# Two-layer transformer trunk with forgetting attention, sliding-window attention and convolutional feed-forward

A Trainium2 kernel in raw Bass, and a series of changes to it. Each change is traced through the code, then its result is given.

Weights stream through four `raw` slots in numbered units. The sync engine loads a unit, `act` writes its rounded high part to `whi`, the vector engine writes the remainder to `wlo`, and the tensor engine multiplies both parts into PSUM. `w_land`, `hi_ready`, `lo_ready` and `unit_done` count these four stages, and outside the up loop act, the vector engine and the tensor engine walk the same lists of steps. In the down projection six pairs of units per column half, kinds `s` and `t`, use seven block products in place of eight. For these the engines form weight sums in `tsum`, split into `thi` and `tlo`, and activation sums through `xf`, `xc` and `xs`.

## The inputs

The reference program's inputs, by name, type and shape:

~~~text
x: float32 [1, 256, 2048]
attn_norm: float32 [2, 2048]
ffn_norm: float32 [2, 2048]
fox_w_in: float32 [1, 2048, 6160]
fox_f_bias: float32 [1, 16]
fox_q_norm: float32 [1, 128]
fox_k_norm: float32 [1, 128]
fox_w_out: float32 [1, 2048, 2048]
swa_w_in: float32 [1, 2048, 2560]
swa_q_norm: float32 [1, 64]
swa_k_norm: float32 [1, 64]
swa_sinks: float32 [1, 32]
swa_w_out: float32 [1, 2048, 2048]
ffn_w_up: float32 [2, 2048, 11264]
ffn_conv_w: float32 [2, 3, 5632]
ffn_conv_b: float32 [2, 5632]
ffn_w_down: float32 [2, 5632, 2048]
~~~

## The kernel

This version passes the check below. Parts that the changes do not touch are left out, as marked.

~~~python
from contextlib import ExitStack
import numpy as np
import concourse.bass as bass
from concourse import mybir
F32 = mybir.dt.float32
F32R = mybir.dt.float32r
ACT = mybir.ActivationFunctionType
ALU = mybir.AluOpType
AX_X = mybir.AxisListType.X
P = 128
D = 2048
T = 256
TT = T // P
KT = D // P
FF = 11 * D // 4
FT = FF // P
LAYERS = 2
EPS = 1e-6
FOX_H, FOX_D = 16, 128
FOX_GROUPS = FOX_H // 4
SWA_H, SWA_KV, SWA_D = 32, 4, 64
SWA_GROUPS = SWA_H // 4
CHUNK = 64
NEG = -1e30
WARM = 11
FILL = 4
RAW = 4
UNIT = 1024
GROUP4 = 8
DOWN_UNITS = FT // 2
UP_GROUPS = FF // 512
OUT_UNITS = KT * D // UNIT
U_FOX = 0
F_AT = 8
U_FOX_OUT = U_FOX + 24 * FOX_GROUPS + 2
U_FFN = [U_FOX_OUT + OUT_UNITS, 0]
U_SWA = U_FFN[0] + 2 * GROUP4 * UP_GROUPS + 4 * DOWN_UNITS
SWA_CHUNKS = 5
U_SWA_OUT = U_SWA + 8 * SWA_CHUNKS
U_FFN[1] = U_SWA_OUT + OUT_UNITS
U_END = U_FFN[1] + 2 * GROUP4 * UP_GROUPS + 4 * DOWN_UNITS
SEVEN = 6
SEVEN_K = [2 * s for s in range(SEVEN)]
PLAIN_K = [k for k in range(DOWN_UNITS) if k not in SEVEN_K]
def down_order():
    order, left = [], [list(PLAIN_K), list(PLAIN_K)]
    def plain(c, n):
        for _ in range(n):
            k = left[c].pop(0)
            order.extend((("d", 2 * c, k), ("d", 2 * c + 1, k)))
    def seven(c, s):
        order.extend((("s", c, SEVEN_K[s]), ("t", c, SEVEN_K[s])))
    def rest(c, n):
        ks = [left[c].pop(0) for _ in range(n)]
        order.extend([("d", 2 * c, k) for k in ks] + [("d", 2 * c + 1, k) for k in ks])
    plain(0, 8)
    for s in range(SEVEN):
        seven(0, s)
        if s < SEVEN - 1:
            plain(0, 1)
    rest(0, len(left[0]))
    rest(1, 2)
    for s in range(SEVEN):
        seven(1, s)
        plain(1, 1)
    rest(1, len(left[1]))
    assert len(order) == 4 * DOWN_UNITS
    return order
DOWN_ORDER = down_order()
FIRST_OF = [min(i for i, s in enumerate(DOWN_ORDER) if s[:2] == ("d", g)) for g in range(4)]
LAST_OF = [max(i for i, s in enumerate(DOWN_ORDER) if s[:2] == ("d", g)) for g in range(4)]
LAST_SEVEN = [max(i for i, s in enumerate(DOWN_ORDER) if s[:2] == ("t", c)) for c in range(2)]
# ... lines 73 to 89 left out
def trunk(nc, x, attn_norm, ffn_norm, fox_w_in, fox_f_bias, fox_q_norm, fox_k_norm, fox_w_out,
# ... lines 91 to 94 left out
    c_rows = nc.dram_tensor("c_rows", (FOX_H, T), F32, kind="Internal").ap()
    with ExitStack() as ctx:
        def sem(name):
            return ctx.enter_context(nc.semaphore(name))
# ... lines 99 to 143 left out
        def rg(name, shape, dt=F32):
            size = int(np.prod(shape[1:])) * 4
            size += -size % 32
            inr[0] += size
            assert inr[0] <= region + FT * 2 * T * 4
            return sb(name, shape, dt, at=inr[0] - size)
# ... lines 150 to 202 left out
        ps = ctx.enter_context(nc.psum_tensor("ps", [P, 8, 512], F32))
# ... lines 204 to 294 left out
        a_gh = sem("a_gh")
        v_glo = sem("v_glo")
        p_half = sem("p_half")
        v_out = sem("v_out")
        v_xf = sem("v_xf")
        v_xc = sem("v_xc")
        a_xh = sem("a_xh")
        v_xs = sem("v_xs")
        v_t = sem("v_t")
        a_th = sem("a_th")
        v_tl = sem("v_tl")
        a_ev = sem("a_ev")
        v_e = sem("v_e")
        def rows(w, k0, kk, c0, cc):
            return w[k0 * P:(k0 + kk) * P, c0:c0 + cc].rearrange("(k p) c -> p k c", p=P)
        fox_in, swa_in = fox_w_in[0], swa_w_in[0]
        fox_cols = [0, D, 2 * D]
        F0 = 3 * D + FOX_H - P
        OUT_EARLY = 4
        SWA_OUT_EARLY = 12
        FOX_ORDER = [(g, j) for g in range(4) for j in range(8)]
        SWA_ORDER = [(g, j) for js in ((0, 1, 2, 3, 4), (5,), (6, 7)) for g in (0, 1) for j in js] + FOX_ORDER[16:]
        def fox_unit(i):
            return U_FOX + (i if i < F_AT else i + 2)
        def x_after(n, g):
            return 4 * (n - 1) + g + 1
        def fox_plan():
            steps = []
            for p in range(FOX_GROUPS + 1):
                h, a, m = 4 * p, 4 * (p - 1), 2 * p
                front = {7: [("sq", m), ("rd", m), ("qn", m)], 15: [("sq", m + 1), ("rd", m + 1), ("qn", m + 1)]}
                new = {7: [("ln", m)],
                       9 if p == 0 else 10: [("qt", 2 * m), ("qe", 2 * m)],
                       15: [("ln", m + 1)],
                       16: [("bm", p)],
                       17: [(kind, 2 * m + e) for kind in ("qt", "qe") for e in (2, 3)],
                       18: [("S", h), ("S", h + 1), ("mx", h), ("mx", h + 1)],
                       19: [("ex", h), ("ex", h + 1)],
                       20: [("S", h + 2), ("S", h + 3), ("pn", h), ("pn", h + 1), ("mx", h + 2), ("mx", h + 3)],
                       21: [("ex", h + 2), ("ex", h + 3)],
                       22: [("pn", h + 2), ("pn", h + 3)],
                       23: [("PT", h), ("PT", h + 1), ("evac_f", p)]}
                new[10] = new.get(10, []) + [("qt", 2 * m + 1), ("qe", 2 * m + 1)]
                if p:
                    new[10] = [(kind, 2 * m + e) for kind in ("qt", "qe") for e in (0, 1)]
                old = {1: [("PT", a + 2), ("PT", a + 3), ("PV", a), ("PV", a + 1), ("oh", a), ("oh", a + 1)],
                       3: [("PV", a + 2), ("PV", a + 3), ("oh", a + 2), ("oh", a + 3)]}
                first = {0: [("xt", 0, 1), ("prep", 0, 3), ("ss", 0, 2)], 1: [("xt", 0, 2), ("ss", 0, 3)], 3: [("xt", 0, 3)],
                         4: [("tab", 0)], 5: [("sum", 0)], 6: [("rcol", 0)],
                         7: [("unit", U_FOX + F_AT, "f", 0, 0), ("unit", U_FOX + F_AT + 1, "f", 0, 1)],
                         8: [("gain", 0), ("stats", 0)], 10: [("f1", 0)], 11: [("f2", 0)], 12: [("send", 0)], 14: [("spread", 0)]}
                for i in range(24 if p < FOX_GROUPS else OUT_EARLY):
                    if p < FOX_GROUPS:
                        steps += front.get(i, [])
                        steps.append(("unit", fox_unit(24 * p + i), "QKV"[i // 8], p, i % 8))
                        steps += new.get(i, [])
# ... lines 351 to 387 left out
        def border_steps(units, n, last):
            steps, waiting = [], None
            for u, kind, g, j in units:
                if j == last:
                    steps.append(("res", n, g, u))
                steps.append(("unit", u, kind, g, j))
                if n <= 3 and waiting is not None:
                    steps += [("xt", n, waiting), ("prep", n, waiting)]
                    waiting = None
                if n <= 3 and j == last:
                    steps.append(("ss", n, g))
                    waiting = g
            return steps
        def out_plan(base, first, n):
            order = FOX_ORDER if n == 1 else SWA_ORDER
            return border_steps([(base + i, "o") + order[i] for i in range(first, OUT_UNITS)], n, 7)
        def down_plan(layer):
            base, n, steps = U_FFN[layer] + 16 * UP_GROUPS, 2 * layer + 2, []
            for i, (kind, g, k) in enumerate(DOWN_ORDER):
                u = base + i
                steps += {1: [("xf", layer)], 4: [("xc", layer)], 7: [("xs", layer)]}.get(i, [])
                for c in range(2):
                    at = i - LAST_SEVEN[c]
                    if at in (1, 2):
                        steps.append(("ev", n, c, at - 1, base + LAST_SEVEN[c]))
                if i in LAST_OF:
                    steps.append(("res", n, g, u))
                steps.append(("unit", u, kind, g, k))
                if n == 2:
                    if i in LAST_OF:
# ... lines 418 to 423 left out
            return steps
        def seven_no(layer, c, k):
            return 2 * SEVEN * layer + SEVEN * c + SEVEN_K.index(k)
        def seven_kind(u):
            for layer in range(LAYERS):
                i = u - U_FFN[layer] - 16 * UP_GROUPS
                if 0 <= i < 4 * DOWN_UNITS and DOWN_ORDER[i][0] != "d":
                    return DOWN_ORDER[i][0], seven_no(layer, *DOWN_ORDER[i][1:])
            return None, None
        def head_bank(h):
            return 4 + h % 2
        def qt_bank(n):
            return 6 if n % 2 and n > 1 else 7
        def pt_bank(n):
            return 6 + n % 2
        def key_start(c):
            return (0, 0, CHUNK, 2 * CHUNK)[c]
        def stats_bank(n):
            return 5 if n == 0 else 7
        def stats_no(n):
            return (1, 2, 0, 3)[n]
        def group_bank(kind, g):
            if kind in "QKV":
                return 2 * ((3 * g + "QKV".index(kind)) % 2)
            if kind == "s":
                return (2, 0, 2, 6)[g]
            return 6 if kind == "o" and g == 3 else 2 * (g % 2)
        def swa_tile(c):
            return 4 if c == 0 else 8
        def xt_banks(n, g):
            return (4, 6, 2, 4)[g] if n == 0 else 4
        def proj_banks(u):
            return 6
        def q_chunks(m):
            return qc[:, m % 2, :, :, :]
        def out_half(m, h):
            return oT[:, 2 * m:2 * m + 2, h, :].rearrange("p f (c t) -> p f c t", c=4)
        def out_acc(m):
            return ps[:, 7, :].rearrange("p (c f t) -> p f c t", c=4, f=2)
        GAIN = (0, 2, 1, 3)
        block = ctx.enter_context(nc.Block())
        @block.sync
        def _(sp):
            def load(u, src, slot):
                n = src.shape[1]
                if not isinstance(u, int) or u >= RAW:
                    sp.wait_ge(lo_ready, u - RAW + 1)
                sp.dma_start(raw[slot][:, :].rearrange("p (k c) -> p k c", k=n), src)\
                    .then_inc(w_land[slot], 16)
            def fox_load(p, i):
                u = fox_unit(24 * p + i)
                load(u, rows(fox_in, 2 * (i % 8), 2, fox_cols[i // 8] + 512 * p, 512), u % RAW)
# ... lines 476 to 536 left out
        def _(act):
            cs = lambda name: consts[:, col[name][0]:col[name][1]]
            act.preload_act_table_set("natural_log_exp_and_others")
            act.dma_start(ident[:, :], cs("ident")).then_inc(i_land, 16)
            act.dma_start(grow[:, 0:2, :], attn_norm.rearrange("l (k p) -> k l p", p=P)).then_inc(g_land, 16)
            def conv_hi(u, slot):
                act.wait_ge(w_land[slot], 16 * (u // RAW + 1))
                if u >= RAW:
                    act.wait_ge(unit_done, u - RAW + 1)
                kind, m = seven_kind(u)
                if kind == "t":
                    act.activation(whi[slot][:, 512:1024], raw[slot][:, 512:1024], ACT.Copy).then_inc(hi_ready, 1)
                    act.wait_ge(v_t, 4 * m + 4)
                    if m:
                        act.wait_ge(v_tl, m)
                    act.activation(thi[:, :, :], tsum[:, :, :], ACT.Copy).then_inc(a_th, 1)
                    return
                act.activation(whi[slot][:, :], raw[slot][:, :], ACT.Copy).then_inc(hi_ready, 1)
            def conv_hi_loop(layer, first, step, i, j):
                u0 = first + j
                act.wait_ge(w_land[u0 % RAW], (step // RAW * 16) * i + 16 * (u0 // RAW + 1))
                act.wait_ge(up_hi, step * i + (step * UP_GROUPS * layer + j + 1))
                act.activation(whi[u0 % RAW][:, :], raw[u0 % RAW][:, :], ACT.Copy).then_inc(hi_ready, 1)
            def square_x(n, g):
                c = slice(512 * g, 512 * g + 512)
# ... lines 562 to 572 left out
            def prep(n, g, part=range(4)):
                for q in part:
                    k = 4 * g + q
                    if q % 2 == 0:
                        act.wait_ge(p_xt, 8 * n + k // 2 + 1)
                    act.activation(hs[:, k, 0, :], ps[:, xt_banks(n, g) + q // 2, T * (q % 2):T * (q % 2) + T], ACT.Copy,
                                   scale=gains[:, GAIN[n], k:k + 1]).then_inc(a_hh, 1)
            def stats(n):
                b = stats_bank(n)
                act.wait_ge(p_ss, stats_no(n))
                act.activation(rln[:, :], ps[:, b, 0:T], ACT.Ln, bias=eps[:, 0:1], scale=1.0 / D).then_inc(a_rln, 1)
                act.wait_ge(a_rln, stats_no(n))
                act.activation(rbc[:, :], rln[:, :], ACT.Exp, scale=-0.5).then_inc(a_r, 1)
            def step(s):
# ... lines 587 to 596 left out
                elif kind == "ev":
                    if s[3] == 0:
                        act.wait_ge(unit_done, s[4] + 1)
                        act.wait_ge(v_tl, SEVEN * (2 * (n // 2 - 1) + s[2] + 1))
                        act.activation(tsum[:, 0, :], ps[:, 6, :], ACT.Copy).then_inc(a_ev, 1)
                elif kind == "xs":
                    act.wait_ge(v_xc, 4 * n + 4)
                    act.activation(xs[:, :, :, 0, :], xc[:, :, 0:3, :], ACT.Copy)
                    act.activation(gs[:, 0:SEVEN, 0, 0, P:T], xc[:, :, 3, :], ACT.Copy).then_inc(a_xh, 1)
                elif kind == "rcol":
                    act.wait_ge(v_ss, n + 1)
# ... lines 608 to 610 left out
                elif kind == "f1":
                    act.wait_ge(unit_done, U_FOX + F_AT + 2)
                    act.wait_ge(f_land, 4 * 16)
                    act.activation(fe[96:128, :], ps[0:32, 6, 0:T], ACT.Copy)
                    act.activation(fz[96:128, :], ps[96:128, 6, 0:T], ACT.Copy).then_inc(a_fz, 1)
                elif kind == "f2":
                    act.wait_ge(v_f, 7)
                    act.activation(fe[96:128, :], fm[96:128, :], ACT.Exp, scale=-1.0).then_inc(a_f, 1)
                    act.wait_ge(a_f, 1)
# ... lines 620 to 644 left out
                    if n:
                        act.wait_ge(f_qn, n)
                    act.activation(rh[:, :], lnh[:, :], ACT.Exp, scale=-0.5).then_inc(f_rk, 1)
                elif kind == "qe":
                    p, m, e = n // 4, n // 2, n % 2
                    act.wait_ge(f_qt, n + 1)
                    act.wait_ge(v_gain, 1)
                    if p:
                        act.wait_ge(p_s, 4 * p)
                    act.activation((kT if m % 2 else qT)[:, 2 * e:2 * e + 2, :], ps[:, qt_bank(n), :].rearrange("p (h t) -> p h t", h=2),
                                   ACT.Copy, scale=(kg if m % 2 else qg)[:, 0:1]).then_inc(f_qe, 1)
                elif kind == "evac_f":
                    act.wait_ge(unit_done, fox_unit(24 * n + 23) + 1)
                    if n:
                        act.wait_ge(p_pv, 4 * n)
                    b = group_bank("V", n)
                    for t in range(TT):
                        last = act.activation(vt[:, t, :], ps[:, b + t, :], ACT.Copy, scale=rcol[:, t:t + 1])
                    last.then_inc(f_v, 1)
# ... lines 664 to 682 left out
                elif kind == "wqe":
# ... lines 684 to 691 left out
                    else:
                        for g in (2 * n - 2, 2 * n - 1):
                            if g >= 2:
                                act.wait_ge(s_s, g - 1)
                            act.activation(q_chunks(g).rearrange("p c f t -> p f c t"),
                                           ps[:, group_bank("W", n) + g % 2, :].rearrange("p (f c t) -> p f c t", f=2, t=CHUNK),
                                           ACT.Copy).then_inc(w_qe, 1)
                elif kind == "wv":
                    act.wait_ge(unit_done, U_SWA + 8)
                    act.wait_ge(a_rc, 2)
                    act.wait_ge(w_qn, 1)
                    for t in range(TT):
                        act.activation(vb[:, 2 * t, :, :],
                                       ps[:, t, T:2 * T].rearrange("p (h d) -> p h d", d=SWA_D),
                                       ACT.Copy, scale=rcol[:, t:t + 1]).then_inc(a_vw, 1)
                    act.wait_ge(a_vw, 2)
                    act.activation(vb[0:CHUNK, 1, :, :], vb[CHUNK:P, 0, :, :], ACT.Copy)
                    act.activation(vb[CHUNK:P, 1, :, :], vb[0:CHUNK, 2, :, :],
                                   ACT.Copy).then_inc(a_v, 1)
                elif kind == "ex":
                    act.wait_ge(v_nm, n + 1)
                    if n >= 4:
                        act.wait_ge(p_pt, n - 3)
                    r = n % 4
                    act.activation(pr[:, r, 0:P], sc[:, n % 2, 0:P], ACT.Exp, bias=nm[:, r, 0:1], accum_out=ls[:, r, 0:1])
                    act.activation(pr[:, r, P:3 * P], sc[:, n % 2, P:3 * P], ACT.Exp, bias=nm[:, r, 1:2],
                                   accum_out=ls[:, r, 1:2]).then_inc(a_ex, 1)
                elif kind == "PT":
                    act.wait_ge(p_pt, n + 1)
                    if n >= 4:
                        act.wait_ge(p_pv, n - 3)
                    act.activation(pT[:, n % 4, :], ps[:, pt_bank(n), 0:3 * P], ACT.Copy).then_inc(a_pt, 1)
                elif kind == "oh":
                    act.wait_ge(p_pv, n + 1)
                    act.activation(oT[:, n, 0, :], ps[:, head_bank(n), 0:T], ACT.Copy).then_inc(a_oh, 1)
                elif kind == "ex2":
                    r = n % 4
                    act.wait_ge(s_nm, n // 2 + 1)
                    act.wait_ge(g_zero, 1)
                    if n >= 4:
                        act.wait_ge(s_pt, n - 3)
# ... lines 733 to 739 left out
                elif kind == "PT2":
# ... lines 741 to 743 left out
                    act.activation(pTs[:, n % 2, :, :], ps[:, 6, :].rearrange("p (e r) -> p e r", e=4),
                                   ACT.Copy).then_inc(s_ptc, 1)
                elif kind == "oh2":
                    act.wait_ge(s_pv, n + 1)
                    act.activation(out_half(n, 0), out_acc(n), ACT.Copy).then_inc(s_oh, 1)
            def ffn(layer):
                base, it0 = U_FFN[layer], UP_GROUPS * layer
                def up_group(i, first):
                    for j in range(16):
                        conv_hi_loop(layer, base + RAW, 16, i, j)
                        if first and j == 0:
                            prep(2 * layer + 1, 3)
                        if first and j == 3:
                            stats(2 * layer + 1)
                            act.preload_act_table_set("silu_and_others")
                        if j == 7:
                            act.wait_ge(unit_done, 16 * i + (base + 8))
                            act.wait_ge(v_tap, 3 * i + (3 * it0 + 1))
                            act.activation(gbuf[:, :, 2:T + 2], ps[:, 0:4, 0:T], ACT.Copy).then_inc(a_g, 1)
                        if j == 11:
                            act.wait_ge(v_tap, 3 * i + (3 * it0 + 4))
                            act.activation(ybuf[:, :, :], ybuf[:, :, :], ACT.Silu).then_inc(a_silu, 1)
                        if j == 15:
                            act.wait_ge(unit_done, 16 * i + (base + 16))
                            act.wait_ge(v_glo, i + (it0 + 1))
                            act.activation(hf[:, :, :], ps[:, 4:8, 0:T], ACT.Copy).then_inc(a_u, 1)
                            act.wait_ge(v_gu, i + (it0 + 1))
                            act.activation(gs[:, i, :, 0, :], hf[:, :, :], ACT.Copy).then_inc(a_gh, 1)
                up_group(0, True)
                with act.Fori(1, UP_GROUPS) as i:
                    up_group(i, False)
                act.preload_act_table_set("natural_log_exp_and_others")
                for s in down_plan(layer):
                    step(s)
# ... lines 778 to 787 left out
            prep(0, 2)
            for s in fox_plan() + out_plan(U_FOX_OUT, OUT_EARLY, 1):
                step(s)
            ffn(0)
            for s in swa_plan() + out_plan(U_SWA_OUT, SWA_OUT_EARLY, 3):
                step(s)
            ffn(1)
        @block.gpsimd
        def _(pool):
            pool.wait_ge(unit_done, U_SWA)
            pool.memset(prs[:, :, 0:2, CHUNK:P], 0.0).then_inc(g_zero, 1)
        @block.vector
        def _(dve):
            tt = dve.tensor_tensor
            def conv_lo(u):
                slot = u % RAW
                dve.wait_ge(hi_ready, u + 1)
                if U_FOX + F_AT <= u < U_FOX + F_AT + 2:
                    cols = lambda buf, c: buf[slot][:, :].rearrange("p (k c) -> p k c", c=P)[:, :, c:c + FOX_H]
                    tt(cols(whi, FOX_H), cols(raw, P - FOX_H), cols(whi, P - FOX_H).bitcast(F32), ALU.subtract).then_inc(lo_ready, 1)
                    return
                kind, m = seven_kind(u)
                if kind == "s":
                    seven_sums(u, m)
                if kind == "t":
                    half = slice(512, 1024)
                    tt(wlo[slot][:, half], raw[slot][:, half], whi[slot][:, half].bitcast(F32), ALU.subtract).then_inc(lo_ready, 1)
                    dve.wait_ge(a_th, m + 1)
                    tt(tlo[:, :, :], tsum[:, :, :], thi[:, :, :].bitcast(F32), ALU.subtract).then_inc(v_tl, 1)
                    return
                tt(wlo[slot][:, :], raw[slot][:, :], whi[slot][:, :].bitcast(F32), ALU.subtract).then_inc(lo_ready, 1)
            def seven_sums(u, m):
                first, second = raw[u % RAW], raw[(u + 1) % RAW]
                b11, b21 = first[:, 0:512], first[:, 512:1024]
                b12, b22 = second[:, 0:512], second[:, 512:1024]
                dve.wait_ge(w_land[u % RAW], 16 * (u // RAW + 1))
                dve.wait_ge(w_land[(u + 1) % RAW], 16 * ((u + 1) // RAW + 1))
                if m:
                    dve.wait_ge(v_tl, m)
                    dve.wait_ge(v_e, 7 * (m // SEVEN))
                tt(tsum[:, 0, :], b11, b12, ALU.add).then_inc(v_t, 1)
                tt(tsum[:, 1, :], b12, b22, ALU.add).then_inc(v_t, 1)
                dve.wait_ge(v_t, 4 * m + 1)
                tt(tsum[:, 2, :], tsum[:, 0, :], b22, ALU.add).then_inc(v_t, 1)
                dve.wait_ge(v_t, 4 * m + 3)
                tt(tsum[:, 3, :], tsum[:, 2, :], b21, ALU.add).then_inc(v_t, 1)
            def seven_out(n, c, part, u):
                e0, q = 7 * (2 * (n // 2 - 1) + c), lambda b: ps[:, b, :]
                c1, c2 = (slice(512 * g, 512 * g + 512) for g in (2 * c, 2 * c + 1))
                if part == 0:
                    dve.wait_ge(unit_done, u + 1)
                    dve.wait_ge(a_ev, e0 // 7 + 1)
                    tt(tsum[:, 0, :], tsum[:, 0, :], q(4), ALU.subtract).then_inc(v_e, 1)
                    tt(xk[:, 0, c1], xk[:, 0, c1], q(4), ALU.add).then_inc(v_e, 1)
                    dve.wait_ge(v_e, e0 + 1)
                    tt(tsum[:, 1, :], tsum[:, 0, :], q(5), ALU.add).then_inc(v_e, 1)
                    tt(xk[:, 1, c1], xk[:, 1, c1], q(7), ALU.add).then_inc(v_e, 1)
                else:
                    dve.wait_ge(v_e, e0 + 3)
                    tt(xk[:, :, c2], xk[:, :, c2], tsum[:, 1:2, :].to_broadcast([P, TT, 512]), ALU.add).then_inc(v_e, 1)
                    dve.wait_ge(v_e, e0 + 4)
                    tt(xk[:, 1, c1], xk[:, 1, c1], tsum[:, 0, :], ALU.subtract).then_inc(v_e, 1)
                    dve.wait_ge(v_e, e0 + 5)
                    tt(xk[:, 1, c2], xk[:, 1, c2], q(7), ALU.subtract).then_inc(v_e, 1)
            def conv_lo_loop(first, step_, i, j):
                u0 = first + j
                slot = u0 % RAW
                dve.wait_ge(hi_ready, step_ * i + (u0 + 1))
                dve.wait_ge(unit_done, step_ * i + (u0 - RAW + 1))
                tt(wlo[slot][:, :], raw[slot][:, :], whi[slot][:, :].bitcast(F32), ALU.subtract).then_inc(lo_ready, 1)
            def residual(n, g, u):
                b = group_bank(("o", "d", "s", "d")[n - 1], g)
                c = slice(512 * g, 512 * g + 512)
                if n % 2 == 0:
                    dve.wait_ge(v_e, 7 * (2 * (n // 2 - 1) + g // 2 + 1))
                if n == 4 and g == 3:
                    for t in range(TT):
                        dve.wait_ge(p_half if t == 0 else unit_done, 1 if t == 0 else u + 1)
                        tt(xk[:, t, c], xk[:, t, c], ps[:, b + t, :], ALU.add).then_inc(v_out, 1)
                else:
                    dve.wait_ge(unit_done, u + 1)
                    tt(xk[:, :, c], xk[:, :, c], ps[:, b:b + 2, :], ALU.add).then_inc(v_x, 1)
            def prep(n, g, part=range(4)):
                for q in part:
# ... lines 872 to 877 left out
            def step(s):
# ... lines 879 to 886 left out
                elif kind == "xf":
                    dve.wait_ge(unit_done, U_FFN[n] + 16 * UP_GROUPS)
                    dve.wait_ge(v_glo, UP_GROUPS * (n + 1) + 1)
                    part = lambda h: gs[:, 0:SEVEN, 0:2, h, :].bitcast(F32)
                    tt(xf[:, :, :, :], part(0), part(1), ALU.add).then_inc(v_xf, 1)
                elif kind == "xc":
                    a11, a21, a12, a22 = (xf[:, :, f, t * P:t * P + P] for f in range(2) for t in range(TT))
# ... lines 894 to 901 left out
                elif kind == "xs":
                    dve.wait_ge(a_xh, n + 1)
                    tt(xs[:, :, :, 1, :], xc[:, :, 0:3, :], xs[:, :, :, 0, :].bitcast(F32), ALU.subtract)
                    tt(gs[:, 0:SEVEN, 0, 1, P:T], xc[:, :, 3, :], gs[:, 0:SEVEN, 0, 0, P:T].bitcast(F32), ALU.subtract).then_inc(v_xs, 1)
                elif kind == "prep":
                    prep(n, s[2])
# ... lines 908 to 914 left out
                elif kind == "f1":
                    r = slice(96, 128)
                    dve.wait_ge(a_fz, 1)
                    tt(fz[r, :], fz[r, :], ps[r, 6, T:2 * T], ALU.add).then_inc(v_f, 1)
                    dve.wait_ge(v_f, 1)
                    tt(fz[r, :], fz[r, :], fe[r, :], ALU.add).then_inc(v_f, 1)
                    dve.wait_ge(v_f, 2)
                    dve.wait_ge(a_r, 1)
                    dve.wait_ge(f_land, 4 * 16)
                    tt(fz[r, :], fz[r, :], rbc[r, :], ALU.mult).then_inc(v_f, 1)
                    dve.wait_ge(v_f, 3)
                    dve.tensor_scalar(fz[r, :], fz[r, :], fb[r, 0:1], None, ALU.add).then_inc(v_f, 1)
                    dve.wait_ge(v_f, 4)
                    dve.memset(fz[96:112, :], 0.0).then_inc(v_f, 1)
                    dve.wait_ge(v_f, 5)
                    dve.tensor_scalar(fm[r, :], fz[r, :], -1.0, None, ALU.mult).then_inc(v_f, 1)
                    dve.wait_ge(v_f, 6)
                    tt(fm[r, :], fm[r, :], fz[r, :], ALU.max).then_inc(v_f, 1)
                    dve.wait_ge(v_f, 7)
                    dve.tensor_scalar(fz[r, :], fz[r, :], 0.0, None, ALU.min).then_inc(v_f, 1)
                elif kind == "gain":
                    dve.wait_ge(f_land, 4 * 16)
                    dve.tensor_scalar(qg[:, :], qg0[:, :], FOX_D ** -0.5, None, ALU.mult).then_inc(v_gain, 1)
                elif kind == "f2":
                    r = slice(96, 128)
                    dve.wait_ge(v_f, 8)
                    dve.wait_ge(a_f, 2)
                    tt(fz[r, :], fe[r, :], fz[r, :], ALU.subtract).then_inc(v_f, 1)
                    dve.wait_ge(v_f, 9)
                    dve.tensor_tensor_scan(nc_k[r, :], ones_t[r, :], fz[r, :], 0.0, ALU.mult, ALU.add).then_inc(v_c, 1)
                elif kind == "rd":
                    dve.wait_ge(f_sq, n + 1)
# ... lines 947 to 960 left out
                elif kind == "bm":
# ... lines 962 to 967 left out
                    tt(bt[:, g4, 0, :], bt[:, g4, 1, :], causal, ALU.add)
                    tt(bt[:, g4, 2, :], bt[:, g4, 2, :], causal, ALU.add).then_inc(v_bm, 1)
                elif kind == "rot":
                    half = SWA_D // 2
# ... lines 972 to 1064 left out
            def ffn(layer):
                base, it0 = U_FFN[layer], UP_GROUPS * layer
                rms4 = rbc[:, None, :].to_broadcast([P, 4, T])
                def up_group(i, first):
                    for j in range(16):
                        conv_lo_loop(base + RAW, 16, i, j)
                        if first and j == 0:
                            prep(2 * layer + 1, 3)
                        if first and j == 1:
                            step(("sum", 2 * layer + 1))
                        if j == 7:
                            dve.wait_ge(a_g, i + (it0 + 1))
                            tt(gbuf[:, :, 2:T + 2], gbuf[:, :, 2:T + 2], ps[:, 0:4, T:2 * T], ALU.add).then_inc(v_gate, 1)
                            dve.wait_ge(v_gate, i + (it0 + 2))
                            dve.wait_ge(a_r, stats_no(2 * layer + 1))
                            tt(gbuf[:, :, 2:T + 2], gbuf[:, :, 2:T + 2], rms4, ALU.mult).then_inc(v_gr, 1)
                            dve.wait_ge(v_gr, i + (it0 + 1))
                            taps = conv[:, layer, :, :].rearrange("p w (i f) -> p w i f", f=4)
                        if 7 <= j < 10:
                            w = j - 7
                            if w:
                                dve.wait_ge(v_tap, 3 * i + (3 * it0 + w + 1))
                            for f in range(4):
                                c = lambda m: taps[:, m, i, f:f + 1]
                                if w == 0:
                                    last = dve.tensor_scalar(ybuf[:, f, :], gbuf[:, f, 0:T], c(0), c(3), ALU.mult, ALU.add)
                                else:
                                    last = dve.scalar_tensor_tensor(ybuf[:, f, :], gbuf[:, f, w:w + T], c(w),
                                                                    ybuf[:, f, :], ALU.mult, ALU.add)
                            last.then_inc(v_tap, 1)
                        if j == 13:
                            dve.wait_ge(a_silu, i + (it0 + 1))
                            tt(ybuf[:, :, :], ybuf[:, :, :], rms4, ALU.mult).then_inc(v_yr, 1)
                        if j == 15:
                            dve.wait_ge(a_u, i + (it0 + 1))
                            tt(hf[:, :, :], hf[:, :, :], ps[:, 4:8, T:2 * T], ALU.add).then_inc(v_up, 1)
                            dve.wait_ge(v_up, i + (it0 + 2))
                            dve.wait_ge(v_yr, i + (it0 + 1))
                            tt(hf[:, :, :], hf[:, :, :], ybuf[:, :, :], ALU.mult).then_inc(v_gu, 1)
                            dve.wait_ge(a_gh, i + (it0 + 1))
                            tt(gs[:, i, :, 1, :], hf[:, :, :], gs[:, i, :, 0, :].bitcast(F32), ALU.subtract).then_inc(v_glo, 1)
                if layer:
                    dve.memset(gbuf[:, :, 0:2], 0.0)
                up_group(0, True)
                with dve.Fori(1, UP_GROUPS) as i:
                    up_group(i, False)
                for s in down_plan(layer):
                    step(s)
# ... lines 1113 to 1136 left out
        def _(pe):
            def mm_hi(slot, kj, f, width, moving, bank, first, last=False):
                c = (kj * width + f) * P
                return pe.matmul(ps[:, bank, :], whi[slot][:, c:c + P], moving.rearrange("p h t -> p (h t)"),
                                 start=first, stop=last)
            def mm_lo(slot, kj, f, width, moving, bank, last):
                c = (kj * width + f) * P
                return pe.matmul(ps[:, bank, 0:T], wlo[slot][:, c:c + P], moving[:, 0, :], start=False, stop=last)
            def mm_x(slot, w, kj, src, h, t, bank, first, last):
                return pe.matmul(ps[:, bank + t, :], src[:, h, t * P:(t + 1) * P], w[slot][:, 512 * kj:512 * kj + 512],
                                 start=first, stop=last)
# ... lines 1148 to 1156 left out
                def product(bank, x, hi, lo, start, stop):
                    pe.matmul(ps[:, bank, :], x(0), hi, start=start, stop=False)
                    pe.matmul(ps[:, bank, :], x(1), hi, start=False, stop=False)
                    return pe.matmul(ps[:, bank, :], x(0), lo, start=False, stop=stop)
# ... lines 1161 to 1178 left out
            def token_unit(s):
# ... lines 1180 to 1190 left out
                for k in (2 * j, 2 * j + 1):
# ... lines 1192 to 1201 left out
                    elif kind == "d" and g == 0:
                        pe.wait_ge(v_glo, UP_GROUPS * (0 if u < U_SWA else 1) + k // 4 + 2)
                if u == U_END - 1:
                    pe.wait_ge(lo_ready, u + 1)
# ... lines 1206 to 1225 left out
            def free_group(s):
# ... lines 1227 to 1249 left out
                if kind == "d":
                    if g == 0:
                        pe.wait_ge(v_gate, UP_GROUPS * (n // 2) + 1)
                elif g == 0:
                    pe.wait_ge(f_qn, 2 * FOX_GROUPS)
                elif g == 1:
                    pe.wait_ge(f_v, FOX_GROUPS)
                elif g == 3:
                    pe.wait_ge(a_pt, FOX_H)
                    pe.wait_ge(f_qe, 4 * FOX_GROUPS)
            def transposes(n, g):
                if n:
                    pe.wait_ge(v_x, x_after(n, g))
                    pe.wait_ge(v_hl, KT * n + 4 * g - (4 if g == 0 else 0))
                    if n == 2 and g == 0:
                        pe.wait_ge(v_up, UP_GROUPS + 1)
                        pe.wait_ge(v_e, 7 * 2)
                else:
                    pe.wait_ge(x_land[g], TT * 16)
# ... lines 1269 to 1291 left out
            def step(s):
# ... lines 1293 to 1310 left out
                    tiles = swa_tile(n) // 2
                    for i in range(tiles):
                        for t in range(TT):
                            last = pe.transpose(ps[:, group_bank("W", n) + i // 2, T * (i % 2) + P * t:T * (i % 2) + P * (t + 1)],
                                                t1[:, t, 2 * i:2 * i + 2, :].rearrange("p h d -> p (h d)"), ident[:, :])
                    last.then_inc(w_qt, 1)
                elif kind == "qt":
                    m, e = n // 2, n % 2
                    pe.wait_ge(f_qn, m + 1)
                    if n > 1:
                        pe.wait_ge(f_qe, n - 1)
                        pe.wait_ge(v_f, 1)
                    elif n:
                        pe.wait_ge(f_qe, n)
                    if n >= 4:
                        pe.wait_ge(a_pt, 4 * (n // 4))
                    for h2 in range(2):
                        for t in range(TT):
                            last = pe.transpose(ps[:, qt_bank(n), T * h2 + P * t:T * h2 + P * (t + 1)],
                                                qtok[:, t, (2 * e + h2) * P:(2 * e + h2 + 1) * P], ident[:, :])
                    last.then_inc(f_qt, 1)
                elif kind == "S":
                    b, i = head_bank(n), n % 4
                    pe.wait_ge(f_qe, 4 * (n // 4) + 3 + i // 2)
                    if n >= 4:
                        pe.wait_ge(v_ol, 4 * (n // 4))
                    if n >= 2:
                        pe.wait_ge(v_mx, n - 1)
                    pe.matmul(ps[:, b, 0:P], qT[:, i, 0:P], kT[:, i, 0:P], start=True, stop=True)
                    pe.matmul(ps[:, b, P:3 * P], qT[:, i, P:2 * P], kT[:, i, :], start=True, stop=True).then_inc(p_s, 1)
                elif kind == "PT":
                    pe.wait_ge(v_pn, n + 1)
                    pe.wait_ge(f_qe, 4 * (n // 4) + 4)
                    if n > 1:
                        pe.wait_ge(a_pt, n - 1)
                    for a in range(3):
                        last = pe.transpose(ps[:, pt_bank(n), a * P:(a + 1) * P], pr[:, n % 4, a * P:(a + 1) * P], ident[:, :])
                    last.then_inc(p_pt, 1)
                elif kind == "PV":
                    pe.wait_ge(a_pt, n + 1)
                    pe.wait_ge(f_v, n // 4 + 1)
                    pe.wait_ge(v_mx, 4 * (n // 4) + 4)
                    if n % 4 >= 2:
                        pe.wait_ge(v_ol, n - 1)
                    b, c = head_bank(n), FOX_D * (n % 4)
                    pe.matmul(ps[:, b, 0:T], vt[:, 0, c:c + FOX_D], pT[:, n % 4, 0:T], start=True, stop=False)
                    pe.matmul(ps[:, b, P:T], vt[:, 1, c:c + FOX_D], pT[:, n % 4, T:3 * P], start=False, stop=True).then_inc(p_pv, 1)
                elif kind == "S2":
                    pe.wait_ge(w_qe, n + 1)
# ... lines 1360 to 1398 left out
            def ffn(layer):
                base, it0, n0 = U_FFN[layer], UP_GROUPS * layer, KT * (2 * layer + 1)
                pe.wait_ge(v_x, x_after(2 * layer + 1, 2))
                def up_group(i, first):
                    for j in range(16):
                        b = 4 * (j // 8)
                        if j == 0:
                            pe.wait_ge(v_gate, i + (it0 + 1))
                        if j == 8:
                            pe.wait_ge(v_up, i + (it0 + 1))
                        if first and j == 4:
                            mean_square(2 * layer + 1)
                        if first and j == 8:
                            pe.wait_ge(a_rln, stats_no(2 * layer + 1))
                            pe.wait_ge(v_x, x_after(2 * layer + 1, 3))
                        row = 1 if first else RAW
                        if j % row:
                            continue
                        order = [(kj, f) for kj in range(2) for f in range(4)]
                        for j2 in range(j, j + row):
                            pe.wait_ge(hi_ready, 16 * i + (base + j2 + 1))
                            for kj, f in order:
                                k = 2 * (j2 % 8) + kj
                                if j < 8:
                                    pe.wait_ge(v_hl, n0 + k + 1)
                                last = mm_hi((base + j2) % RAW, kj, f, 4, hs[:, k, :, :], b + f, k == 0)
                            last.then_inc(up_hi, 1)
                        for j2 in range(j, j + row):
                            pe.wait_ge(lo_ready, 16 * i + (base + j2 + 1))
                            for kj, f in order:
                                k = 2 * (j2 % 8) + kj
                                last = mm_lo((base + j2) % RAW, kj, f, 4, hs[:, k, :, :], b + f, k == KT - 1)
                            last.then_inc(unit_done, 1)
                        if first and j == 0:
                            transposes(2 * layer + 1, 3)
                up_group(0, True)
                with pe.Fori(1, UP_GROUPS) as i:
                    up_group(i, False)
                for s in down_plan(layer):
                    step(s)
# ... lines 1439 to 1455 left out
_INS = ["x", "attn_norm", "ffn_norm", "fox_w_in", "fox_f_bias", "fox_q_norm", "fox_k_norm", "fox_w_out",
        "swa_w_in", "swa_q_norm", "swa_k_norm", "swa_sinks", "swa_w_out", "ffn_w_up", "ffn_conv_w",
        "ffn_conv_b", "ffn_w_down"]
def kernel(**inputs):
# ... lines 1460 to 1463 left out
    for name in _INS:
        a = np.ascontiguousarray(inputs[name])
        arrays[f"in_{name}"] = a
        args.append(nc.dram_tensor(f"in_{name}", a.shape, mybir.dt.from_np(a.dtype), kind="ExternalInput").ap())
    args.append(nc.dram_tensor("out_x", (1, T, D), F32, kind="ExternalOutput").ap())
# ... lines 1469 to 1472 left out
~~~

## The check

Each version is built for the chip and then run in the instruction-level simulator with its race detector on. The run must end, and the outputs must be finite and agree with the reference within bounds. A version can fail by a data race (a PSUM bank conflict among them), a semaphore race, a deadlock, NaN or inf, wrong values, a read of memory that it has not written, or a refusal by the build. The simulator fills memory that was never written with NaN and refuses most reads of bytes that still belong to an earlier tile.

## Change 1, to the kernel above

~~~diff
--- before.py
+++ after.py
@@ -53,11 +53,11 @@
     def rest(c, n):
         ks = [left[c].pop(0) for _ in range(n)]
         order.extend([("d", 2 * c, k) for k in ks] + [("d", 2 * c + 1, k) for k in ks])
-    plain(0, 8)
+    plain(0, 4)
     for s in range(SEVEN):
         seven(0, s)
         if s < SEVEN - 1:
-            plain(0, 1)
+            plain(0, 2)
     rest(0, len(left[0]))
     rest(1, 2)
     for s in range(SEVEN):
@@ -324,21 +324,19 @@
                 h, a, m = 4 * p, 4 * (p - 1), 2 * p
                 front = {7: [("sq", m), ("rd", m), ("qn", m)], 15: [("sq", m + 1), ("rd", m + 1), ("qn", m + 1)]}
                 new = {7: [("ln", m)],
-                       9 if p == 0 else 10: [("qt", 2 * m), ("qe", 2 * m)],
+                       9: [("qt", 2 * m), ("qe", 2 * m)],
+                       10: [("qt", 2 * m + 1), ("qe", 2 * m + 1)],
                        15: [("ln", m + 1)],
                        16: [("bm", p)],
-                       17: [(kind, 2 * m + e) for kind in ("qt", "qe") for e in (2, 3)],
-                       18: [("S", h), ("S", h + 1), ("mx", h), ("mx", h + 1)],
+                       17: [("qt", 2 * m + 2), ("qe", 2 * m + 2)],
+                       18: [("S", h), ("S", h + 1), ("qt", 2 * m + 3), ("qe", 2 * m + 3), ("mx", h), ("mx", h + 1)],
                        19: [("ex", h), ("ex", h + 1)],
                        20: [("S", h + 2), ("S", h + 3), ("pn", h), ("pn", h + 1), ("mx", h + 2), ("mx", h + 3)],
                        21: [("ex", h + 2), ("ex", h + 3)],
-                       22: [("pn", h + 2), ("pn", h + 3)],
-                       23: [("PT", h), ("PT", h + 1), ("evac_f", p)]}
-                new[10] = new.get(10, []) + [("qt", 2 * m + 1), ("qe", 2 * m + 1)]
-                if p:
-                    new[10] = [(kind, 2 * m + e) for kind in ("qt", "qe") for e in (0, 1)]
-                old = {1: [("PT", a + 2), ("PT", a + 3), ("PV", a), ("PV", a + 1), ("oh", a), ("oh", a + 1)],
-                       3: [("PV", a + 2), ("PV", a + 3), ("oh", a + 2), ("oh", a + 3)]}
+                       22: [("PT", h), ("pn", h + 2), ("pn", h + 3)],
+                       23: [("PT", h + 1), ("evac_f", p)]}
+                old = {0: [("PT", a + 2), ("PV", a), ("oh", a)], 1: [("PT", a + 3), ("PV", a + 1), ("oh", a + 1)],
+                       2: [("PV", a + 2), ("oh", a + 2)], 3: [("PV", a + 3), ("oh", a + 3)]}
                 first = {0: [("xt", 0, 1), ("prep", 0, 3), ("ss", 0, 2)], 1: [("xt", 0, 2), ("ss", 0, 3)], 3: [("xt", 0, 3)],
                          4: [("tab", 0)], 5: [("sum", 0)], 6: [("rcol", 0)],
                          7: [("unit", U_FOX + F_AT, "f", 0, 0), ("unit", U_FOX + F_AT + 1, "f", 0, 1)],
@@ -405,7 +403,7 @@
             base, n, steps = U_FFN[layer] + 16 * UP_GROUPS, 2 * layer + 2, []
             for i, (kind, g, k) in enumerate(DOWN_ORDER):
                 u = base + i
-                steps += {1: [("xf", layer)], 4: [("xc", layer)], 7: [("xs", layer)]}.get(i, [])
+                steps += {0: [("xf", layer)], 1: [("xc", layer)], 2: [("xs", layer)]}.get(i, [])
                 for c in range(2):
                     at = i - LAST_SEVEN[c]
                     if at in (1, 2):
@@ -651,7 +649,7 @@
                     act.wait_ge(v_gain, 1)
                     if p:
                         act.wait_ge(p_s, 4 * p)
-                    act.activation((kT if m % 2 else qT)[:, 2 * e:2 * e + 2, :], ps[:, qt_bank(n), :].rearrange("p (h t) -> p h t", h=2),
+                    act.activation((kT if m % 2 else qT)[:, 2 * e:2 * e + 2, :], ps[:, 7, :].rearrange("p (h t) -> p h t", h=2),
                                    ACT.Copy, scale=(kg if m % 2 else qg)[:, 0:1]).then_inc(f_qe, 1)
                 elif kind == "evac_f":
                     act.wait_ge(unit_done, fox_unit(24 * n + 23) + 1)
@@ -720,7 +718,7 @@
                     act.wait_ge(p_pt, n + 1)
                     if n >= 4:
                         act.wait_ge(p_pv, n - 3)
-                    act.activation(pT[:, n % 4, :], ps[:, pt_bank(n), 0:3 * P], ACT.Copy).then_inc(a_pt, 1)
+                    act.activation(pT[:, n % 4, :], ps[:, 6, 0:3 * P], ACT.Copy).then_inc(a_pt, 1)
                 elif kind == "oh":
                     act.wait_ge(p_pv, n + 1)
                     act.activation(oT[:, n, 0, :], ps[:, head_bank(n), 0:T], ACT.Copy).then_inc(a_oh, 1)
@@ -1317,16 +1315,11 @@
                 elif kind == "qt":
                     m, e = n // 2, n % 2
                     pe.wait_ge(f_qn, m + 1)
-                    if n > 1:
-                        pe.wait_ge(f_qe, n - 1)
-                        pe.wait_ge(v_f, 1)
-                    elif n:
+                    if n:
                         pe.wait_ge(f_qe, n)
-                    if n >= 4:
-                        pe.wait_ge(a_pt, 4 * (n // 4))
                     for h2 in range(2):
                         for t in range(TT):
-                            last = pe.transpose(ps[:, qt_bank(n), T * h2 + P * t:T * h2 + P * (t + 1)],
+                            last = pe.transpose(ps[:, 7, T * h2 + P * t:T * h2 + P * (t + 1)],
                                                 qtok[:, t, (2 * e + h2) * P:(2 * e + h2 + 1) * P], ident[:, :])
                     last.then_inc(f_qt, 1)
                 elif kind == "S":
@@ -1340,11 +1333,12 @@
                     pe.matmul(ps[:, b, P:3 * P], qT[:, i, P:2 * P], kT[:, i, :], start=True, stop=True).then_inc(p_s, 1)
                 elif kind == "PT":
                     pe.wait_ge(v_pn, n + 1)
-                    pe.wait_ge(f_qe, 4 * (n // 4) + 4)
-                    if n > 1:
-                        pe.wait_ge(a_pt, n - 1)
+                    if n > 0:
+                        pe.wait_ge(a_pt, n)
+                    else:
+                        pe.wait_ge(v_f, 1)
                     for a in range(3):
-                        last = pe.transpose(ps[:, pt_bank(n), a * P:(a + 1) * P], pr[:, n % 4, a * P:(a + 1) * P], ident[:, :])
+                        last = pe.transpose(ps[:, 6, a * P:(a + 1) * P], pr[:, n % 4, a * P:(a + 1) * P], ident[:, :])
                     last.then_inc(p_pt, 1)
                 elif kind == "PV":
                     pe.wait_ge(a_pt, n + 1)
~~~

The change gives `qt` transposes bank 7 and `PT` transposes bank 6, respaces the FoX steps, brings the first `seven` forward and moves `xf`, `xc`, `xs` to the first three down units. Two things are to be checked: whether the waits on `f_qe`, `a_pt` and `v_f` order every write of banks 6 and 7 after its previous readers, and whether `xs` precedes the first `seven_sums`.

`qt` n writes bank 7 and `qe` n reads it, adding one to `f_qe`. For n > 0 the transpose waits for `f_qe` at n, which `qe` n - 1 supplies; for n = 0 the diff leaves bank and waits alone. `PT` n writes bank 6 and act's copy adds one to `a_pt`; `pe.wait_ge(a_pt, n)` holds it behind copy n - 1. `PT` 0 follows the `f` units: act copies bank 6 and raises `a_fz`, and the vector add that waits for `a_fz` and reads `ps[r, 6, T:2 * T]` makes `v_f` 1. Output group 3 takes both banks after `a_pt` and `f_qe` reach 16. Each of these writes follows its readers. `S` h needs `f_qe` at 4p + 3, which `qe` 2m + 2 at step 17 supplies.

`plain(0, 4)` puts the first `s` at down unit 8. The up loop converts `base + RAW + j`, ending with down unit 3, so conversion runs four units ahead and unit 8 falls at step 4. `xf`, `xc` and `xs` stand at steps 0, 1 and 2, ahead of those sums.

Verdict: it passes the check.

Result: the version passed the check.

## Change 2, on top of change 1

This one passes the check and is taken as given; some later changes start from it.

~~~diff
--- before.py
+++ after.py
@@ -430,10 +430,6 @@
             return None, None
         def head_bank(h):
             return 4 + h % 2
-        def qt_bank(n):
-            return 6 if n % 2 and n > 1 else 7
-        def pt_bank(n):
-            return 6 + n % 2
         def key_start(c):
             return (0, 0, CHUNK, 2 * CHUNK)[c]
         def stats_bank(n):
~~~

## Change 3, on top of change 2

~~~diff
--- before.py
+++ after.py
@@ -57,7 +57,7 @@
     for s in range(SEVEN):
         seven(0, s)
         if s < SEVEN - 1:
-            plain(0, 2)
+            plain(0, 1)
     rest(0, len(left[0]))
     rest(1, 2)
     for s in range(SEVEN):
~~~

The change puts one plain pair instead of two between the first column half's `seven` pairs, leaving the surplus to `rest(0, ...)`. Two things are to be checked: whether `thi`, `tlo` and `tsum` are free of their readers when the next pair, now four units later, rewrites them, and whether `LAST_SEVEN`, `LAST_OF` and the `ev` and `res` steps derived from them still fall in a workable order.

The pairs now start at down units 8, 12, 16, 20, 24 and 28, so a `t` unit u follows the previous one at u - 4. Before casting into `thi`, `conv_hi` waits for `unit_done` at `u - RAW + 1`, which counts unit u - 4; matmuls finish in program order (the Trainium skill, "TensorE: Matmul & The Clock Gate"). `act.wait_ge(v_tl, m)` adds that the vector engine has read `thi`. `tlo` is written behind `a_th` at `m + 1`, hence behind the same `unit_done`. `seven_sums` waits for `v_tl` at m, and that subtraction waited for act's cast, so both readers of `tsum` are past.

Four pairs, then six sevens with five pairs between them, fill units 0 to 29; `rest(0, 7)` fills 30 to 43. `LAST_SEVEN[0]` is 29, `LAST_OF[0]` 36 and `LAST_OF[1]` 43. The `ev` steps at 30 and 31 raise `v_e` by 4 and 3, and `res` at 36 and 43 waits for 7. Pair 6, at unit 48, waits for the same 7 before it rewrites `tsum`. The steps stay in workable order.

Verdict: it passes the check.

Result: the version passed the check.

## Change 4, to the kernel above

~~~diff
--- before.py
+++ after.py
@@ -301,6 +301,7 @@
         a_xh = sem("a_xh")
         v_xs = sem("v_xs")
         v_t = sem("v_t")
+        p_t = sem("p_t")
         a_th = sem("a_th")
         v_tl = sem("v_tl")
         a_ev = sem("a_ev")
@@ -546,7 +547,8 @@
                 kind, m = seven_kind(u)
                 if kind == "t":
                     act.activation(whi[slot][:, 512:1024], raw[slot][:, 512:1024], ACT.Copy).then_inc(hi_ready, 1)
-                    act.wait_ge(v_t, 4 * m + 4)
+                    act.wait_ge(p_t, 2 * m + 2)
+                    act.wait_ge(v_t, 2 * m + 2)
                     if m:
                         act.wait_ge(v_tl, m)
                     act.activation(thi[:, :, :], tsum[:, :, :], ACT.Copy).then_inc(a_th, 1)
~~~

The change adds a semaphore `p_t` and makes the `t` branch of `conv_hi` wait for `p_t` and `v_t` at `2 * m + 2` instead of `v_t` at `4 * m + 4`. Two things are to be checked: whether the new `v_t` count covers all four writes of `tsum` by `seven_sums`, and whether some engine raises `p_t` to the awaited value.

`seven_sums` raises `v_t` four times per pair: for `tsum` blocks 0 and 1, for block 2 after `4 * m + 1`, and for block 3 after `4 * m + 3`. The `t` branch casts all of `tsum[:, :, :]`. For m = 0 the new threshold `2 * m + 2` is 2, met while blocks 2 and 3 are unordered. That is a second fault, a race, but `act.wait_ge(p_t, 2 * m + 2)` stands in front of it.

`p_t` is created by this diff, which attaches no `then_inc(p_t, ...)` anywhere. Layer 0's down units start at 130 + 176 = 306, so the first `t` unit, down unit 17, is unit 323. Act raises `hi_ready` for it and then waits for 2 on a count that stays 0. `thi` is not written and `a_th` stays 0. The vector engine raises `lo_ready` for unit 323 and stops at `dve.wait_ge(a_th, m + 1)`. Unit 324 gets neither half, the load of unit 328 waits for its `lo_ready`, and `unit_done` never reaches `U_SWA`, where gpsimd waits. Every engine is parked: a deadlock.

Verdict: it deadlocks.

Result: the version deadlocked.

~~~text
DeadlockException: Deadlock detected!
simulate(): machine quiescent with 9 timeline(s) still parked — deadlock:
  The program has branches, so an instruction said to be still to come may never run.
  Core 0: ACT is stuck at I-2247 (EventSemaphore, just before kernel.py:554): p_t (Sem206) is 0 and must be >= 2. Nothing found on this core adds to it.
  Core 0: PL is stuck at I-3612 (Memset, kernel.py:800): unit_done (Sem115) is 323 and must be >= 394. PE I-9525 (Matmult, kernel.py:1162) would add 1, but comes 12 instructions after I-9513, where PE is stuck; 262 more instructions would add to it.
  Core 0: SP is stuck at I-597 (DMACopy, kernel.py:472): lo_ready (Sem114) is 324 and must be >= 325. DVE I-4658 (TensorTensor, kernel.py:820) would add 1, but comes 1 instruction after I-4656, where DVE is stuck; 261 more instructions would add to it.
[cut]
~~~

## Change 5, on top of change 2

~~~diff
--- before.py
+++ after.py
@@ -53,7 +53,7 @@
     def rest(c, n):
         ks = [left[c].pop(0) for _ in range(n)]
         order.extend([("d", 2 * c, k) for k in ks] + [("d", 2 * c + 1, k) for k in ks])
-    plain(0, 4)
+    plain(0, 3)
     for s in range(SEVEN):
         seven(0, s)
         if s < SEVEN - 1:
~~~

The change shortens the opening run of plain pairs in `down_order` from four to three, so the first `seven` starts at down unit 6 instead of 8. Two things are to be checked: whether `xs`, issued at down unit 2, precedes the vector engine's conversion of that first `s` unit, and whether the `raw` and `whi` slots of each shifted `s` and `t` unit remain correctly guarded.

`down_plan` adds `xs` at i = 2 ahead of that step's `unit`. The up loop converts `base + RAW + j`, so its last trip, i = 10 and j = 15, converts down unit 3. The down steps go on one unit each: units 4 and 5 at steps 0 and 1, and unit 6, the first `s`, at step 2. In the vector program `xs` therefore stands ahead of pair 0's `seven_sums`. It has waited for `a_xh`, which act raises after reading `xc` behind `v_xc` at `4 * n + 4`.

In layer 0 the first pair is units 312 and 313, in slots 0 and 1. The guards depend on u alone. `load` waits for `lo_ready` at u - 3, which counts the slot's previous unit; `conv_hi` waits for `unit_done` at u - 3 before it rewrites `whi`; `wlo` follows `hi_ready`. `seven_sums` waits for both `w_land` slots at 16 * 79, and it stands ahead of both units' `lo_ready` increments in a strict FIFO queue (the Trainium skill, "PSUM — Partial Sum Buffer"). No reload overtakes its reads, and the pairs at 12, 18, 24, 30 and 36 follow the same formulas.

Verdict: it passes the check.

Result: the version passed the check.
